# A change to a kernel

A Trainium2 kernel in raw Bass. Each change is traced through the code before it is run; then its result is given, and at the end why.

## The inputs

From the reference program:

~~~python
D_MODEL = 2048
BATCH = 1
SEQ = 512
DEPTH = 1
DEC_BATCH = 1
DEC_SEQ = 64
PAST_LEN = 128
CHUNK = 64
N_MIXERS = 4
D_MIX = D_MODEL
GROUP_W = D_MIX // N_MIXERS
SSM_HEAD_DIM = 64
SSM_HEADS = GROUP_W // SSM_HEAD_DIM
SSM_GROUPS = 2
SSM_STATE = 128
SSM_CONV = 4
SSM_CONV_DIM = GROUP_W + 2 * SSM_GROUPS * SSM_STATE
HGRN_HEAD_DIM = 128
HGRN_HEADS = GROUP_W // HGRN_HEAD_DIM
HGRN_F_FLOOR = 1e-30
FOX_HEAD_DIM = 64
FOX_HEADS = GROUP_W // FOX_HEAD_DIM
FOX_Q_BLOCK = 128
FOX_F_BIAS_INIT = 2.0
LRU_BLOCKS = 4
LRU_BLOCK_W = GROUP_W // LRU_BLOCKS
LRU_CONV = 4
LRU_C = 8.0
D_FF = -(-8 * D_MODEL // (3 * 256)) * 256
EPS = 1e-6
IN_WIDTHS = (GROUP_W, SSM_CONV_DIM, SSM_HEADS,
             GROUP_W, GROUP_W, GROUP_W, GROUP_W,
             GROUP_W, GROUP_W, GROUP_W, FOX_HEADS, GROUP_W,
             GROUP_W, GROUP_W)
D_IN = sum(IN_WIDTHS)
kernel_name = 'hybrid_ssd_hgrn2_fox_rglru_stream_step'
~~~

The reference program's inputs, by name, type and shape:

~~~text
x_prompt: float32 [1, 512, 2048]
x_sample: float32 [1, 64, 2048]
cache_fox_k: float32 [1, 1, 128, 8, 64]
cache_fox_v: float32 [1, 1, 128, 8, 64]
cache_fox_logf: float32 [1, 1, 128, 8]
state_ssm_conv: float32 [1, 1, 3, 1024]
state_ssm: float32 [1, 1, 8, 128, 64]
state_hgrn: float32 [1, 1, 4, 128, 128]
state_lru_conv: float32 [1, 1, 3, 512]
state_lru: float32 [1, 1, 512]
ln1: float32 [1, 2048]
ln2: float32 [1, 2048]
w_in: float32 [1, 2048, 6672]
w_out: float32 [1, 2048, 2048]
ssm_conv_w: float32 [1, 4, 1024]
ssm_conv_b: float32 [1, 1024]
ssm_dt_bias: float32 [1, 8]
ssm_a_log: float32 [1, 8]
ssm_d: float32 [1, 8]
ssm_norm: float32 [1, 512]
hgrn_lb_logits: float32 [1, 512]
hgrn_norm: float32 [1, 512]
fox_q_norm: float32 [1, 64]
fox_k_norm: float32 [1, 64]
fox_f_bias: float32 [1, 8]
lru_conv_w: float32 [1, 4, 512]
lru_conv_b: float32 [1, 512]
lru_w_r: float32 [1, 4, 128, 128]
lru_b_r: float32 [1, 512]
lru_w_i: float32 [1, 4, 128, 128]
lru_b_i: float32 [1, 512]
lru_lambda: float32 [1, 512]
w_gate: float32 [1, 2048, 5632]
w_up: float32 [1, 2048, 5632]
w_down: float32 [1, 5632, 2048]
~~~

## The kernel

This version passes the check below. Parts that the changes do not touch are left out, as marked.

~~~python
from contextlib import ExitStack
import concourse.bass as bass
from concourse import mybir
ACT = mybir.ActivationFunctionType
ALU = mybir.AluOpType
AX = mybir.AxisListType
F32 = mybir.dt.float32
F32R = mybir.dt.float32r
I8 = mybir.dt.int8
P = 128
D = 2048
KT = D // P
NP_TOK, NS_TOK = 512, 64
TOK = NP_TOK + NS_TOK
HT = TOK // 2
# ... lines 16 to 48 left out
def plan_phase1():
    blocks = [("small", 0, None, 0)]
    for u, (kind, n) in enumerate(UNITS):
# ... lines 52 to 62 left out
    for u, (kind, n) in enumerate(UNITS):
# ... lines 64 to 82 left out
    first = UNITS.index(("lru", 0))
# ... lines 84 to 86 left out
    for part, n, after in lru:
# ... lines 88 to 96 left out
BLOCKS, ORDER, TAIL = plan_phase1()
N1 = len(BLOCKS)
N2 = KT
EVACUATED = {blk[:3]: n + 1 for n, blk in enumerate(BLOCKS)}
Y_TILES, Y_AFTER = [], []
for _kind, _n in UNITS:
# ... lines 103 to 122 stand in the diff
    for v in range(u - 1, max(u - 3, -1), -1):
# ... lines 124 to 134 stand in the diff
def fox_middle(after):
    if after[:2] == ("stage", "fox") and after[3] in FOX_STEPS:
        return after[2], FOX_STEPS[after[3]][0]
    return None
def hybrid_layer(nc, a, o):
# ... lines 140 to 142 left out
    with ctx:
        def fixed(name, shape, dt=F32):
            return ctx.enter_context(nc.sbuf_tensor(name, shape, dt))
        ident = fixed("ident", [P, P])
# ... lines 147 to 150 left out
        def at(offset, name, shape, dt=F32):
            with ExitStack() as stack:
                if offset:
                    stack.enter_context(nc.sbuf_tensor(f"below_{name}", [P, offset // 4], F32))
                return stack.enter_context(nc.sbuf_tensor(name, shape, dt))
# ... lines 156 to 160 left out
        with ExitStack() as r0:
            xT0 = r0.enter_context(nc.sbuf_tensor("xT0", [P, KT, TOK], F32))
            xtok = r0.enter_context(nc.sbuf_tensor("xtok", [P, 5, D], F32))
# ... lines 164 to 171 left out
        with ExitStack() as r1:
            def arena(name, shape, dt=F32):
                return r1.enter_context(nc.sbuf_tensor(name, shape, dt))
# ... lines 175 to 202 left out
            with nc.sbuf_tensor("scratch", [P, 7872], F32) as scratch:
                pass
            with nc.sbuf_tensor("fox_scratch", [P, 5824], F32), nc.sbuf_tensor("fx_ch", [P, 2, 704], F32R) as fx_chs:
# ... lines 206 to 215 left out
        f_raw = [at(i * 178176, f"f_raw{i}", [P, 32 * P]) for i in range(2)]
        s_buf = [at(16384 + i * 4096, f"s_buf{i}", [P, 8 * P]) for i in range(2)]
        f_hi = [at(24576 + i * 8192, f"f_hi{i}", [P, 8 * P], F32R) for i in range(3)]
        f_lo = [at(28672 + i * 8192, f"f_lo{i}", [P, 8 * P], F32R) for i in range(3)]
# ... lines 220 to 236 stand in the diff
        def tiles(ap, u):
            return ap[:, 0:pairs_of(u) * P].rearrange("p (j c) -> p j c", c=P)
        def source(u, p):
            if p in (1, 4):
                return tiles(s_buf[1], u)
            if p == 2:
                return tiles(s_buf[0], u)
            return quadrant(u, *{0: (0, 0), 3: (1, 0), 5: (0, 1), 6: (1, 1)}[p])
# ... lines 245 to 250 stand in the diff
            0, 1, 2, 3, 7, 11, 15, 19, 21, 23, 25, 29, 30)
# ... lines 252 to 278 left out
        pair = [ctx.enter_context(nc.psum_tensor(f"pair{i}", [P, 1024], F32)) for i in range(4)]
        def banks(t, n=HT):
            return t[:, :].rearrange("p (b n) -> p b n", b=2)[:, :, 0:n]
        def two(ap):
            return ap.rearrange("p (b n) -> p b n", b=2)
        def raw_half(n_half):
            block, h = raw[(n_half // 2) % 2], n_half % 2
# ... lines 286 to 298 stand in the diff
        y_done y_stored
# ... lines 300 to 305 left out
        """.split():
# ... lines 307 to 314 stand in the diff
        block = ctx.enter_context(nc.Block())
        class Own:
            def __init__(self, eng, step_name):
                self.eng, self.step_name, self.count = eng, step_name, {}
            def tell(self, ins, name):
                self.count[name] = self.count.get(name, 0) + 1
                ins.then_inc(S[name], 1)
            def mark(self, ins, name):
                self.tell(ins, name)
                self.eng.wait_ge(S[name], self.count[name])
# ... lines 325 to 327 left out
        def _(sp):
            def load_vectors():
# ... lines 330 to 339 left out
                for name, r, j, n in (("ssm_conv_w", R_SCW, 4, 8), ("lru_conv_w", R_LCW, 4, 4)):
                    sp.dma_start(prow(r, j * n), a[name][0].rearrange("j (n p) -> (j n) p", p=P)
                                 ).then_inc(S["prow_loaded"], 16)
                for name, r, j, n in (("state_ssm_conv", R_SCS, 3, 8), ("state_lru_conv", R_LCS, 3, 4)):
                    sp.dma_start(prow(r, j * n), a[name][0, 0].rearrange("j (n p) -> (j n) p", p=P)
                                 ).then_inc(S["prow_loaded"], 16)
                for name, r in (("fox_q_norm", R_QN), ("fox_k_norm", R_KN)):
                    for k in range(2):
                        sp.dma_start(prow(r, 1)[:, 64 * k:64 * k + 64], a[name]).then_inc(S["prow_loaded"], 16)
            for c, (t_0, n) in enumerate(CHUNKS):
# ... lines 350 to 356 stand in the diff
                    sp.wait_ge(S["lo_done"], 2 * n - 2)
                dst = raw[n % 2][:, :].rearrange("p (k c) -> p k c", c=P)
                if kind == "small":
                    sp.dma_start(dst[:, :, 0:64], w_in[:, :, W_CF:W_CF + 64]).then_inc(S["raw0_loaded"], 16)
                    sp.dma_start(dst[:, :, 64:P], w_in[:, :, W_DT:W_DT + 64]).then_inc(S["raw0_loaded"], 16)
                else:
                    c0 = column_of(kind, unit, pt)
# ... lines 364 to 376 left out
            def load_w_out(n):
                sp.wait_ge(S["lo_done"], 2 * n - 2)
                c0 = (n - N1) * P
                sp.dma_start(raw[n % 2][:, :].rearrange("p (k c) -> p k c", c=P), w_out[:, :, c0:c0 + P]
                             ).then_inc(S[f"raw{n % 2}_loaded"], 16)
            w_gate = a["w_gate"][0].rearrange("(k p) c -> p k c", p=P)
            w_up = a["w_up"][0].rearrange("(k p) c -> p k c", p=P)
            def load_unit(u):
                loaded = S[f"f_raw{u % 2}_loaded"]
                if u < UG:
                    dst = f_raw[u % 2][:, :].rearrange("p (k i c) -> p k i c", i=2, c=P)
# ... lines 388 to 420 stand in the diff
            sp.wait_ge(S["oc_stored"], 96)
# ... lines 422 to 429 left out
            sp.wait_ge(S["norm_lo"], KT)
# ... lines 431 to 435 left out
                spill_x(k)
# ... lines 437 to 459 stand in the diff
            own.step(pool.memset(ones[:, :], 1.0))
            own.step(pool.memset(const[:, :], 0.0))
            own.step(pool.memset(const[:, 0:1], EPS))
            own.mark(pool.affine_select(out=ident[:, :], in_=ones[:, :], compare_op=ALU.is_equal, fill=0.0, base=0,
                                        pattern=[[-1, P]], channel_multiplier=1), "ident_made")
            def lo_half(u):
                value, at = u if isinstance(u, tuple) else (u, u)
                pool.wait_ge(S["hi_done"], value + 1)
                src, hi, lo = raw_half(at)
# ... lines 469 to 506 left out
            with pool.Fori(0, whole) as i:
                for j in range(4):
# ... lines 509 to 539 stand in the diff
                return nc.tensor.matmul(out, lhsT, rhs, start=start, stop=stop, **kw)
            def gemm_half(value, at, h, dst, inputs_of=None, middle=None):
                pe.wait_ge(S["lo_done"], value + 1)
                wh, wl = w_hi[at % RING], w_lo[at % RING]
                for k in range(8):
# ... lines 545 to 551 left out
                    first, last = (h == 0 and k == 0), (h == 1 and k == 7)
# ... lines 553 to 561 left out
            def chunk_transposes(dst, src):
                for c, (t_0, n) in enumerate(CHUNKS):
                    m = pe.transpose(dst[0:n, c * P:(c + 1) * P], src[:, t_0:t_0 + n], ident[:, :])
                return m
            pe.wait_ge(S["ident_made"], 1)
            def token_sums(c):
                t_0, n = CHUNKS[c]
# ... lines 569 to 575 stand in the diff
                        pe.wait_ge(S["xt_copied"], i - 5)
                    bank = pair[(i % 6) // 2][:, 512 * (i % 2):512 * (i % 2) + 512]
                    for r in range(4):
                        k = 4 * q + r
                        m = pe.transpose(bank[:, r * n:(r + 1) * n], xtok[0:n, c, k * P:(k + 1) * P], ident[0:n, 0:n])
# ... lines 581 to 791 left out
            for task, after in zip(ORDER, ORDER[1:] + [("end",)]):
# ... lines 793 to 799 left out
                else:
                    _, kind, n, s, u = task
# ... lines 802 to 824 left out
                wout_block(j, j, j == 0)
# ... lines 826 to 881 stand in the diff
                out_step(3, c)
        @block.scalar
        def _(act):
            own = Own(act, "act_step")
            def fn(out, in_, f, **kw):
                return nc.scalar.activation(out, in_, f, **kw)
            def hi_half(value, at):
# ... lines 889 to 892 left out
                if at >= RING:
                    act.wait_ge(S["half_used"], value - 3)
                src, hi, _ = raw_half(at)
                fn(hi, src, ACT.Copy).then_inc(S["hi_done"], 1)
            def squares(out, src, name):
                own.tell(fn(out, src, ACT.Square), name)
            def rstd_of(out, psum, width, name, src_name, count):
                act.wait_ge(S[src_name], count)
# ... lines 901 to 907 stand in the diff
            own.mark(fn(pcol[:, :], pair[2][:, 0:192], ACT.Copy), "pcol_ready")
            hi_half(0, 0)
            hi_half(1, 1)
            for k in range(KT):
# ... lines 912 to 929 left out
            def evacuate(n):
                kind, unit, pt, u = BLOCKS[n]
# ... lines 932 to 942 left out
                slot = {"B": 0, "C": 1, "x0": 2, "x1": 3, "z0": 4, "z1": 5, "q": 0, "f": 1, "i": 2, "g": 3,
# ... lines 944 to 1167 left out
            for task, after in zip(ORDER, ORDER[1:] + [("end",)]):
# ... lines 1169 to 1180 left out
                else:
                    _, kind, n, s, u = task
# ... lines 1183 to 1195 left out
            split_y(range(12, KT))
            def wout_squares(k):
                act.wait_ge(S["x2_done"], k + 1)
                if k >= 2:
# ... lines 1200 to 1206 stand in the diff
                    act.wait_ge(S["s_made"], 4 * u + {1: 2, 2: 1, 3: 3, 4: 4}[p])
                else:
                    act.wait_ge(S[f"f_raw{u % 2}_loaded"], 32 * (u // 2 + 1))
                if s + 2 >= 3:
                    act.wait_ge(S["f_used"], s)
                own.tell(fn(tiles(f_hi[(s + 2) % 3], u), source(u, p), ACT.Copy), "f_hi_done")
            def x_hi_slot(p):
                src = {0: xq[:, B11], 1: gx_t[:, 0], 2: gx_t[:, 4], 3: gx_t[:, 3], 4: xq[:, B22], 5: xq[:, B21],
                       6: gx_t[:, 0]}[p]
                if p >= 4:
                    act.wait_ge(S["in_lo"], {4: 2, 5: 10, 6: 12}[p])
# ... lines 1218 to 1251 stand in the diff
                for h in range(2):
                    n_half = 2 * (N1 + j) + h + 3
                    if n_half < 2 * (N1 + N2):
                        hi_half(n_half, n_half)
                if j == N2 - 1:
                    act.wait_ge(S["norm_lo"], KT)
# ... lines 1258 to 1262 left out
            rstd_of(two(rstd2[:, :]), banks(pair[3]), D, "rstd_ready", "ss_psum", 2)
            for s in range(PRODUCTS):
                if s < 7:
# ... lines 1266 to 1275 stand in the diff
                out_copy(3, c)
            for i in range(4):
                act.wait_ge(S[f"out_stored{i}"], 80)
# ... lines 1279 to 1285 left out
        def _(dve):
            own = Own(dve, "dve_step")
            V = nc.vector
            def tt(out, x, y, op):
                return V.tensor_tensor(out, x, y, op)
# ... lines 1291 to 1297 left out
            for c, (t_0, n) in enumerate(CHUNKS):
                for q in range(4):
                    i = 4 * c + q
                    dve.wait_ge(S["xt_psum"], i + 1)
                    bank = pair[(i % 6) // 2][:, 512 * (i % 2):512 * (i % 2) + 4 * n]
# ... lines 1303 to 1583 left out
            def fox_dve(n, i):
# ... lines 1585 to 1587 left out
                bank = pair[2][:, 512 * (i % 2):512 * (i % 2) + 512]
# ... lines 1589 to 1667 left out
            for task in ORDER:
                if task[0] == "stage":
                    _, kind, n, s, u = task
# ... lines 1671 to 1681 left out
            def add_residual(k):
# ... lines 1683 to 1687 left out
                own.tell(tt(ss2[:, :], ss2[:, :], sq2[k % 2][:, :], ALU.add), "x2_summed")
# ... lines 1689 to 1706 stand in the diff
                             "lo_by_dve")
# ... lines 1708 to 1722 left out
            def x_slot(p):
                t1, t2, t3 = gx_t[:, 4], gx_t[:, 0], gx_t[:, 3]
# ... lines 1725 to 1743 left out
                elif p == 4:
                    dve.wait_ge(S["x_made"], 38)
                    x_combined(t2, xq[:, B21], t2)
                    x_lo_slot(4, xq[:, B22])
                elif p == 5:
# ... lines 1749 to 1828 stand in the diff
            for k in range(4, N2):
# ... lines 1830 to 1833 left out
            for s in range(PRODUCTS):
                if s < 7:
                    x_slot(s)
# ... lines 1837 to 1843 stand in the diff
           (1, 1, 512, 8), (1, 1, 3, 512), (1, 1, 512)]
# ... lines 1845 to 1847 left out
def kernel(**inputs):
# ... lines 1849 to 1853 left out
    for name, value in inputs.items():
        value = np.ascontiguousarray(value)
# ... lines 1856 to 1861 left out
~~~

## The check

Each version is built for the chip and then run in the instruction-level simulator with its race detector on. The run must end, and the outputs must be finite and agree with the reference within bounds. A version can fail by a data race, a semaphore race, a deadlock, NaN or inf, wrong values, a read of memory that it has not written, or a refusal by the build. The simulator fills memory that was never written with NaN and refuses most reads of bytes that still belong to an earlier tile.

## Change 1, to the kernel above

~~~diff
--- before.py
+++ after.py
@@ -103,20 +103,27 @@
     Y_TILES += {"ssd": [2 * _n, 2 * _n + 1], "hgrn": [4 + _n], "fox": [8 + _n], "lru": [12 + _n]}[_kind]
     Y_AFTER.append(len(Y_TILES))
 POS = range(7)
+IN_FIRST = (0, 1, 2, 3, 4, 5, 6)
+IN_SECOND = (0, 1, 2, 3, 5, 4, 6)
 UG = FF // P
-CHUNK_PAIRS = (5, 5, 4, 4, 4)
-CHUNK_AT = (0, 5, 10, 14, 18)
-NC = len(CHUNK_PAIRS)
 UD = KT // 2
-U_ALL = UG + NC * UD
+FIRST = (0, 0, 1, 2, 4, 6, 9, 10, 11, 12, 13, 15, 18, 19, 20, 21, 22, 24, 30, 30, 30, 30)
+SLOTS = 6
+U_ALL = UG + FIRST[-1] + UD
 LAST_C = U_ALL - UD
 PRODUCTS = 7 * U_ALL
-POOL_LO = (0, 5)
-DVE_LO = (1, 2, 3, 4, 6)
-def chunk_of(u):
-    return (u - UG) // UD
+PLACE = (0, 4, 3, 5, 1, 2, 6)
+def at_step(s):
+    u, i = divmod(s, 7)
+    return u, (IN_FIRST if u < UG else IN_SECOND)[i]
+def step_of(u, p):
+    return 7 * u + (IN_FIRST if u < UG else IN_SECOND).index(p)
+def window_of(u):
+    t = u - UG
+    inside = [m for m, f in enumerate(FIRST) if f <= t < f + UD]
+    return inside[0], inside[-1] + 1
 def pairs_of(u):
-    return 8 if u < UG else CHUNK_PAIRS[chunk_of(u)]
+    return 8 if u < UG else window_of(u)[1] - window_of(u)[0]
 def banks_of(u):
     return u % 2 if u < LAST_C else 0
 def before_in_banks(u):
@@ -124,11 +131,9 @@
         if banks_of(v) == banks_of(u):
             return v
     return None
-def chunk_after(u):
-    if u >= UG - 1 and (u - (UG - 1)) % UD == 0 and u < LAST_C:
-        return (u - (UG - 1)) // UD
-    return None
-X_BACK = ((0, 1), (1, 1), (2, 2), (2, 2), (3, 4), (3, 4), (3, 4), (3, 4))
+def read_of(u, k):
+    t = u - UG
+    return ("banks_copied", UG + 4 * t + k) if t < UD else ("u_evac", 5 * UG + UD + 4 * (t - UD) + k)
 OUT_AT = {7 * (LAST_C + 2 * q + 2) + 2 * c + 2: (q, c) for q in range(3) for c in range(5)}
 FOX_ITEMS = [(_hh, 4) for _hh in range(2)] + [(_hh, _tb) for _tb in range(4) for _hh in range(2)]
 FOX_STEPS = {s: (2 * s - 8, 2 * s - 7) for s in range(4, 9)}
@@ -220,17 +225,23 @@
         gx_hi = at(49152, "gx_hi", [P, 7, 8, HT], F32R)
         gx_lo = at(113664, "gx_lo", [P, 7, 8, HT], F32R)
         gx_t = at(113664, "gx_t", [P, 7, 8, HT])
-        glu = [at(194560 + i * 2304, f"glu{i}", [P, TOK]) for i in range(2)]
-        up = at(199168, "up", [P, TOK])
-        p1_sb, u2_sb, q5_sb = [at(201472 + i * 1152, f"pre{i}", [P, HT]) for i in range(3)]
-        t_sb = at(204928, "t_sb", [P, 4, HT])
-        stage = [at(209536 + i * 5760, f"stage{i}", [P, 5, HT]) for i in range(2)]
-        dx_hi = [at(113664 - (p + 1) * 5760, f"dx_hi{p}", [P, 5, HT], F32R) for p in POS]
-        dx_lo = [at(178176 - (p + 1) * 5760, f"dx_lo{p}", [P, 5, HT], F32R) for p in POS]
-        xT = [at(49152 + i * 64512, f"xT_half{i}", [P, 8, TOK]) for i in range(2)]
-        y_tok = [at(209536 + i * 2048, f"y_tok{i}", [P, 512]) for i in range(4)]
-        def xT_tile(k):
-            return xT[k // 8][:, k % 8, :]
+        glu_t = at(194560, "glu_t", [P, 8, HT])
+        glu_lo = at(194560 + 1152, "glu_lo", [P, 7, HT], F32R)
+        up = at(203776, "up", [P, 2, HT])
+        p1_sb, u2_sb, q5_sb = [at(206080 + i * 1152, f"pre{i}", [P, HT]) for i in range(3)]
+        glu_hi = at(209536, "glu_hi", [P, 7, HT], F32R)
+        places = [113664 - (i + 1) * 8064 for i in range(8)] + [194496 + i * 8064 for i in range(3)]
+        places = [(places[0], 168960)] + [(places[2 * i - 1], places[2 * i]) for i in range(1, SLOTS)]
+        dx_hi = [at(hi, f"dx_hi{i}", [P, 7, HT], F32R) for i, (hi, lo) in enumerate(places)]
+        dx_lo = [at(lo, f"dx_lo{i}", [P, 7, HT], F32R) for i, (hi, lo) in enumerate(places)]
+        acc = [at(113664 + v * 6912, f"acc{v}", [P, 6, HT]) for v in range(UD)]
+        x_back = at(218688, "x_back", [P, 4, HT])
+        y_tok = [at((12288 if i < 2 else 190400) + i % 2 * 2048, f"y_tok{i}", [P, 512]) for i in range(4)]
+        def y_tile(k):
+            return acc[k // 2][:, k % 2 * 2:k % 2 * 2 + 2, :].rearrange("p t n -> p (t n)")
+        def glu(u, t=None):
+            g = u % 2 * 2
+            return glu_t[:, g:g + 2, :] if t is None else glu_t[:, g + 1 - t, :]
         def quadrant(u, i, h):
             n = pairs_of(u)
             return f_raw[u % 2][:, 0:4 * n * P].rearrange("p (h j i c) -> p h j i c", h=2, i=2, c=P)[:, h, :, i, :]
@@ -245,6 +256,8 @@
         def psum_of(u, which):
             t = pair[2 * banks_of(u) + which // 2]
             return t[:, 512 * (which % 2):512 * (which % 2) + HT]
+        def psum_two(u, which):
+            return banks(pair[2 * banks_of(u) + which // 2])
         X, Y, Z, W = range(4)
         BANK_OF = (X, Y, Z, W, Z, X, W)
         C_BIAS, C_SGN, C_A, C_LS8, C_NLS8, C_LB, C_1MLB, C_NM, C_RS, C_RI, C_T, C_QN, C_SD = (
@@ -286,13 +299,13 @@
             src = block[:, h * 8 * P:(h + 1) * 8 * P].rearrange("p (k c) -> p k c", k=8)
             return src, *[w[n_half % RING][:, :].rearrange("p (k c) -> p k c", k=8) for w in (w_hi, w_lo)]
         xT_dram = nc.dram_tensor("xT_spill", [KT, P, TOK], F32, kind="Internal").ap()
-        glu_dram = nc.dram_tensor("glu_spill", [UG // 2, 7, P, HT], F32, kind="Internal").ap()
+        glu_dram = nc.dram_tensor("glu_spill", [UG // 2, 2, P, 7, HT], F32, kind="Internal").ap()
         mixed_dram = nc.dram_tensor("mixed_spill", [KT, P, TOK], F32, kind="Internal").ap()
         S = {}
         for name in """
         dve_step act_step pool_step
         ident_made consts_made raw0_loaded raw1_loaded hi_done lo_done half_used evac_done
-        x_loaded0 x_loaded1 x_loaded2 x_loaded3 x_loaded4 prow_loaded prow_zeroed pcol_psum pcol_ready
+        rows_loaded0 rows_loaded1 rows_loaded2 rows_loaded3 rows_loaded4 rows_loaded5 prow_loaded prow_zeroed pcol_psum pcol_ready
         xt_psum xt_copied xt_spilled x_squared ss_psum rstd_ready norm_t norm_hi norm_lo h_lo_even h_lo_odd
         cols_set bias_loaded cache_loaded lru_w_loaded ssm_in_loaded hgrn_in_loaded
         sm_abs sm_exp sm_a sm_arg_ready sm_rows_ready sm_past_psum sm_tr sm_col sm_tot sm_tot_psum sm_etot sm_fox sm_fox2 logf_out
@@ -307,8 +320,8 @@
             S[name] = ctx.enter_context(nc.semaphore(name))
         for name in """
         y_loaded xT_loaded0 xT_loaded x2_done x2_squared x2_summed
-        f_raw0_loaded f_raw1_loaded s_made f_hi_done lo_by_pool lo_by_dve f_used p1_ready u_evac x_taken
-        x_made in_hi in_lo glu_ready t_made glu_spilled stage0_loaded stage1_loaded x_added
+        f_raw0_loaded f_raw1_loaded s_made f_hi_done lo_by_dve f_used banks_copied u_evac x_taken
+        x_made in_hi in_lo glu_ready t_made glu_spilled y_ready
         out_psum out_copied0 out_copied1 out_stored0 out_stored1 out_stored2 out_stored3
         """.split():
             S[name] = ctx.enter_context(nc.semaphore(name))
@@ -350,7 +363,7 @@
                 if c == 3:
                     load_vectors()
                 src = a["x_prompt"][0, t_0:t_0 + n, :] if c < 4 else a["x_sample"][0]
-                sp.dma_start(xtok[0:n, c, :], src).then_inc(S[f"x_loaded{c}"], 16)
+                sp.dma_start(xtok[0:n, c, :], src).then_inc(S[f"rows_loaded{c}"], 16)
             w_in = a["w_in"][0].rearrange("(k p) c -> p k c", p=P)
             for n, (kind, unit, pt, u) in enumerate(BLOCKS):
                 if n >= 2:
@@ -388,33 +401,36 @@
                     for i, w in enumerate((w_gate, w_up)):
                         sp.dma_start(dst[:, :, i, :], w[:, :, u * P:(u + 1) * P]).then_inc(loaded, 16)
                 else:
-                    n, j0, c0 = pairs_of(u), CHUNK_AT[chunk_of(u)], (u - UG) % UD * 2 * P
-                    dst = f_raw[u % 2][:, 0:4 * n * P].rearrange("p (h j c) -> p h j c", h=2, c=2 * P)
-                    src = a["w_down"][0][2 * j0 * P:2 * (j0 + n) * P, c0:c0 + 2 * P].rearrange(
-                        "(j h p) c -> h p j c", h=2, p=P)
+                    (j0, j1), c0 = window_of(u), (u - UG) % UD * 2 * P
+                    dst = f_raw[u % 2][:, 0:4 * (j1 - j0) * P].rearrange("p (h j c) -> p h j c", h=2, c=2 * P)
+                    src = a["w_down"][0][2 * j0 * P:2 * j1 * P, c0:c0 + 2 * P].rearrange("(j h p) c -> h p j c", h=2, p=P)
                     for h in range(2):
                         sp.dma_start(dst[:, h], src[h]).then_inc(loaded, 16)
             def next_unit(u):
-                sp.wait_ge(S["lo_by_pool"], 2 * u + 2)
-                sp.wait_ge(S["lo_by_dve"], 5 * u + 5)
+                sp.wait_ge(S["lo_by_dve"], 7 * u + 7)
                 if u + 2 < U_ALL:
                     load_unit(u + 2)
             def spill_x(k):
                 sp.wait_ge(S["x2_done"], k + 1)
                 sp.dma_start(xT_dram[k].rearrange("p (t n) -> p t n", t=2), x_tile(k)).then_inc(S["xt_spilled"], 16)
             def spill_glu(j):
-                sp.wait_ge(S["t_made"], 4 * j + 4)
-                for dst, src in ((glu_dram[j, 0], glu[0][:, 0:HT]), (glu_dram[j, 4], glu[1][:, HT:TOK]),
-                                 (glu_dram[j, 5], glu[1][:, 0:HT]), (glu_dram[j, 6], t_sb[:, 3, :]),
-                                 (glu_dram[j, 1:4].rearrange("q p n -> p q n"), t_sb[:, 0:3, :])):
-                    sp.dma_start(dst, src).then_inc(S["glu_spilled"], 16)
-            def load_stage(c, p):
-                i, j0, n = 7 * c + p, CHUNK_AT[c], CHUNK_PAIRS[c]
-                sp.wait_ge(S["glu_spilled"], 80 * (j0 + n))
-                if i >= 2:
-                    sp.wait_ge(S["in_lo"], 14 + i - 1)
-                sp.dma_start(stage[i % 2][:, 0:n, :], glu_dram[j0:j0 + n, p].rearrange("j p n -> p j n")
-                             ).then_inc(S[f"stage{i % 2}_loaded"], 16)
+                sp.wait_ge(S["in_hi"], 14 + j + 1)
+                sp.dma_start(glu_dram[j, 0], glu_hi[:, :, :].bitcast(F32)).then_inc(S["glu_spilled"], 16)
+                sp.wait_ge(S["in_lo"], 14 + j + 1)
+                sp.dma_start(glu_dram[j, 1], glu_lo[:, :, :].bitcast(F32)).then_inc(S["glu_spilled"], 16)
+            def load_pair(m):
+                if m < SLOTS:
+                    sp.wait_ge(S["f_used"], 7 * (UG - 1) + min(2 * m + 1, 7))
+                    sp.wait_ge(S["glu_spilled"], 32 * (m + 1 if m < 4 else UG // 2))
+                else:
+                    sp.wait_ge(S["f_used"], 7 * (UG + FIRST[m - SLOTS] + UD))
+                for i, dst in enumerate((dx_hi, dx_lo)):
+                    sp.dma_start(dst[m % SLOTS][:, :, :].bitcast(F32), glu_dram[m, i]).then_inc(S[f"rows_loaded{m % SLOTS}"], 16)
+            def load_x(v):
+                if v > 0:
+                    sp.wait_ge(S["x_made"], 40 + v)
+                sp.dma_start(x_back[:, :, :].rearrange("p (k t) n -> p k (t n)", k=2),
+                             xT_dram[2 * v:2 * v + 2].rearrange("k p t -> p k t")).then_inc(S["xT_loaded"], 16)
             load_w_out(N1)
             load_w_out(N1 + 1)
             sp.wait_ge(S["y_done"], 16)
@@ -437,23 +453,23 @@
             sp.wait_ge(S["half_used"], 2 * (N1 + N2))
             load_unit(1)
             for u in range(U_ALL):
-                c = chunk_after(u)
-                if c is None:
-                    next_unit(u)
-                else:
-                    for p in range(5):
-                        load_stage(c, p)
-                    next_unit(u)
-                    load_stage(c, 5)
-                    load_stage(c, 6)
+                if u == UG - 1:
+                    load_pair(0)
+                    load_pair(1)
+                next_unit(u)
+                if u == UG - 1:
+                    load_pair(2)
+                    load_pair(3)
                 if u < UG and u % 2 == 1:
                     spill_glu(u // 2)
-                if u == UG - 1:
-                    sp.wait_ge(S["f_used"], 7 * UG)
-                    for m in range(KT // 2):
-                        sp.dma_start(xT[m // 4][:, 2 * m % 8:2 * m % 8 + 2, :],
-                                     xT_dram[2 * m:2 * m + 2].rearrange("k p t -> p k t")
-                                     ).then_inc(S[f"x_loaded{X_BACK[m][0]}"], 16)
+                if u == UG:
+                    load_pair(4)
+                    load_pair(5)
+                for m in range(SLOTS, UG // 2):
+                    if UG + FIRST[m - SLOTS] + UD - 1 == u:
+                        load_pair(m)
+                if 0 <= u - UG - 2 * UD + 1 < UD:
+                    load_x(u - UG - 2 * UD + 1)
         @block.gpsimd
         def _(pool):
             own = Own(pool, "pool_step")
@@ -509,31 +525,6 @@
                     lo_half((i * 4 + (done + j), done + j))
             for u in range(done + whole * 4, before):
                 lo_half(u)
-            def lo_ahead(s):
-                u, p = divmod(s + 2, 7)
-                if p in POOL_LO and u < U_ALL:
-                    pool.wait_ge(S["f_hi_done"], s + 3)
-                    slot = (s + 2) % 3
-                    pool.tensor_tensor(tiles(f_lo[slot], u), source(u, p), tiles(f_hi[slot], u).bitcast(F32),
-                                       ALU.subtract).then_inc(S["lo_by_pool"], 1)
-            def combine_glu(j):
-                pool.wait_ge(S["glu_ready"], 2 * j + 2)
-                if j > 0:
-                    pool.wait_ge(S["glu_spilled"], 80 * j)
-                b11, b12 = glu[0][:, 0:HT], glu[0][:, HT:TOK]
-                b21, b22 = glu[1][:, 0:HT], glu[1][:, HT:TOK]
-                t2, t1, t3, t4 = [t_sb[:, i, :] for i in range(4)]
-                pool.tensor_tensor(t1, b12, b11, ALU.subtract).then_inc(S["t_made"], 1)
-                pool.tensor_tensor(t3, b22, b12, ALU.subtract).then_inc(S["t_made"], 1)
-                pool.wait_ge(S["t_made"], 4 * j + 1)
-                pool.tensor_tensor(t2, b22, t1, ALU.subtract).then_inc(S["t_made"], 1)
-                pool.wait_ge(S["t_made"], 4 * j + 3)
-                pool.tensor_tensor(t4, b21, t2, ALU.subtract).then_inc(S["t_made"], 1)
-            for s in range(-2, PRODUCTS):
-                lo_ahead(s)
-                u, p = divmod(s, 7)
-                if p == 1 and 2 <= u <= UG and u % 2 == 0:
-                    combine_glu(u // 2 - 1)
         @block.tensor
         def _(pe):
             def mm(out, lhsT, rhs, start=True, stop=True, **kw):
@@ -569,7 +560,7 @@
                 pe.wait_ge(S["x_squared"], c + 1)
                 return mm(pair[3][:, t_0:t_0 + n], ss_tok[0:n, c:c + 1].to_broadcast([n, P]), ident[0:n, 0:n])
             for c, (t_0, n) in enumerate(CHUNKS):
-                pe.wait_ge(S[f"x_loaded{c}"], 16)
+                pe.wait_ge(S[f"rows_loaded{c}"], 16)
                 for q in range(4):
                     i = 4 * c + q
                     if i >= 6:
@@ -826,56 +817,62 @@
             pe.wait_ge(S["x2_summed"], N2)
             pe.wait_ge(S["x2_done"], N2)
             sum_over_partitions(pair[3], ss2, ones).then_inc(S["ss_psum"], 1)
-            def product(u, p):
-                s, n, v = 7 * u + p, pairs_of(u), before_in_banks(u)
-                if v is not None:
+            def product(s):
+                u, p = at_step(s)
+                n, v = pairs_of(u), before_in_banks(u)
+                if v is not None and v < UG:
                     if p == 0:
                         pe.wait_ge(S["x_taken"], v + 1)
                     elif p < 4:
                         pe.wait_ge(S["u_evac"], 5 * v + (1, 4, 5)[p - 1])
-                if p == 4:
-                    pe.wait_ge(S["u_evac"], 5 * u + 2)
-                elif p == 5:
-                    pe.wait_ge(S["p1_ready"], u + 1)
-                elif p == 6:
-                    pe.wait_ge(S["u_evac"], 5 * u + 3)
+                elif v is not None and p < 4:
+                    name, value = read_of(v, 3 if p < 2 else 4)
+                    pe.wait_ge(S[name], value)
+                    if p == 1 and v < UG + UD:
+                        pe.wait_ge(S["u_evac"], 5 * UG + v - UG + 1)
+                if u < UG:
+                    if p == 4:
+                        pe.wait_ge(S["u_evac"], 5 * u + 2)
+                    elif p == 5:
+                        pe.wait_ge(S["banks_copied"], u + 1)
+                    elif p == 6:
+                        pe.wait_ge(S["u_evac"], 5 * u + 3)
+                elif p > 3:
+                    name, value = read_of(u, 1 if p == 5 else 2)
+                    pe.wait_ge(S[name], value)
                 if u == 1 and p == 2:
                     pe.wait_ge(S["rstd_ready"], 2)
-                if u < UG:
-                    x_hi, x_lo = gx_hi[:, 6 - p], gx_lo[:, 6 - p]
-                else:
-                    x_hi, x_lo = dx_hi[p], dx_lo[p]
-                    if (u - UG) % UD == 0:
-                        pe.wait_ge(S["in_lo"], 14 + 7 * chunk_of(u) + p + 1)
-                if p in POOL_LO:
-                    pe.wait_ge(S["lo_by_pool"], 2 * u + POOL_LO.index(p) + 1)
-                else:
-                    pe.wait_ge(S["lo_by_dve"], 5 * u + DVE_LO.index(p) + 1)
+                pe.wait_ge(S["lo_by_dve"], s + 1)
                 wh, wl, dst = f_hi[s % 3], f_lo[s % 3], psum_of(u, BANK_OF[p])
                 for j in range(n):
                     if u == 0 and j % 4 == 0:
                         pe.wait_ge(S["in_lo"], 2 * p + j // 4 + 1)
+                    if u < UG:
+                        x_hi, x_lo = gx_hi[:, 6 - p, j, :], gx_lo[:, 6 - p, j, :]
+                    else:
+                        m = window_of(u)[0] + j
+                        if p == 0 and FIRST[m] == u - UG:
+                            pe.wait_ge(S[f"rows_loaded{m % SLOTS}"], (16 if m % SLOTS < 5 else 0) + 32 * (m // SLOTS + 1))
+                        x_hi, x_lo = dx_hi[m % SLOTS][:, PLACE[p], :], dx_lo[m % SLOTS][:, PLACE[p], :]
                     for q, (w, x) in enumerate(((wh, x_hi), (wh, x_lo), (wl, x_hi))):
-                        m = mm(dst, w[:, j * P:(j + 1) * P], x[:, j, :], p < 4 and j == 0 and q == 0,
+                        m = mm(dst, w[:, j * P:(j + 1) * P], x, p < 4 and j == 0 and q == 0,
                                j == n - 1 and q == 2, skip_group_check=p > 3)
                 m.then_inc(S["f_used"], 1)
             def out_step(q, c):
                 i = 5 * q + c
                 t_0, n = CHUNKS[c]
-                pe.wait_ge(S["x_added"], 3 * (LAST_C - UG + 2 * q + 2))
-                pe.wait_ge(S["x_taken"], LAST_C + 2 * q + 2)
+                pe.wait_ge(S["y_ready"], 3 * (2 * q + 2))
                 if i == 0:
-                    v = max(u for u in range(LAST_C) if u % 2 == 1)
-                    pe.wait_ge(S["u_evac"], 5 * v + 5)
-                    pe.wait_ge(S["x_taken"], v + 1)
+                    name, value = read_of(max(u for u in range(LAST_C) if u % 2 == 1), 4)
+                    pe.wait_ge(S[name], value)
                 if i >= 4:
                     pe.wait_ge(S[f"out_copied{i % 2}"], i // 2 - 1)
                 bank = pair[2 + i % 4 // 2][0:n, 512 * (i % 2):512 * (i % 2) + 512]
                 for f in range(4):
-                    m = pe.transpose(bank[:, f * P:(f + 1) * P], xT_tile(4 * q + f)[:, t_0:t_0 + n], ident[:, :])
+                    m = pe.transpose(bank[:, f * P:(f + 1) * P], y_tile(4 * q + f)[:, t_0:t_0 + n], ident[:, :])
                 m.then_inc(S["out_psum"], 1)
             for s in range(PRODUCTS):
-                product(*divmod(s, 7))
+                product(s)
                 if s in OUT_AT:
                     out_step(*OUT_AT[s])
             for c in range(5):
@@ -901,7 +898,7 @@
                 own.step(fn(out, psum, ACT.Ln, scale=1.0 / width, bias=eps_col))
                 own.mark(fn(out, out, ACT.Exp, scale=-0.5), name)
             for c, (t_0, n) in enumerate(CHUNKS):
-                act.wait_ge(S[f"x_loaded{c}"], 16)
+                act.wait_ge(S[f"rows_loaded{c}"], 16)
                 own.mark(fn(sq0[0:n, :], xtok[0:n, c, :], ACT.Square, accum_out=ss_tok[0:n, c:c + 1]), "x_squared")
             rstd_of(rstd0, pair[3][:, 0:TOK], D, "rstd_ready", "ss_psum", 1)
             act.wait_ge(S["pcol_psum"], 1)
@@ -1200,7 +1197,7 @@
                     act.wait_ge(S["x2_summed"], k - 1)
                 own.tell(fn(two(sq2[k % 2][:, :]), x_tile(k), ACT.Square), "x2_squared")
             def hi_ahead(s):
-                u, p = divmod(s + 2, 7)
+                u, p = at_step(s + 2)
                 if u >= U_ALL:
                     return
                 if p in (1, 2, 3, 4):
@@ -1218,34 +1215,47 @@
                 for b in range(2):
                     act.wait_ge(S["x_made"], {0: 4 * b + 4, 1: 27 + b, 2: 17 + b, 3: 29 + b, 4: 26, 5: 38, 6: 39 + b}[p])
                     own.tell(fn(gx_hi[:, 6 - p, 4 * b:4 * b + 4, :], src[:, 4 * b:4 * b + 4, :], ACT.Copy), "in_hi")
-            def d_hi_slot(c, p, u):
-                i, n = 7 * c + p, CHUNK_PAIRS[c]
-                act.wait_ge(S[f"stage{i % 2}_loaded"], 16 * (i // 2 + 1))
-                act.wait_ge(S["f_used"], 7 * u + p + 1)
-                own.tell(fn(dx_hi[p][:, 0:n, :], stage[i % 2][:, 0:n, :], ACT.Copy), "in_hi")
+            def glu_hi_of(j):
+                act.wait_ge(S["t_made"], 4 * j + 4)
+                if j > 0:
+                    act.wait_ge(S["glu_spilled"], 32 * j)
+                own.tell(fn(glu_hi[:, :, :], glu_t[:, 1:8, :], ACT.Copy), "in_hi")
             def evacuate_unit(u, p):
                 if p == 0:
                     act.wait_ge(S["f_used"], 7 * u + 1)
                     if u > 0:
                         act.wait_ge(S["u_evac"], 5 * u - 4)
-                    own.tell(fn(p1_sb[:, :], psum_of(u, X), ACT.Copy), "p1_ready")
-                elif p == 5 and u < UG:
+                    own.tell(fn(p1_sb[:, :], psum_of(u, X), ACT.Copy), "banks_copied")
+                elif p == 5:
                     act.wait_ge(S["f_used"], 7 * u + 6)
                     if u >= 2:
-                        act.wait_ge(S["glu_spilled"], 80 * (u // 2))
-                    fn(glu[u % 2][:, 0:HT], psum_of(u, X), ACT.Silu)
+                        act.wait_ge(S["glu_spilled"], 32 * (u // 2))
+                    fn(glu(u, 0), psum_of(u, X), ACT.Silu)
                     act.wait_ge(S["u_evac"], 5 * u + 4)
-                    own.tell(fn(glu[u % 2][:, HT:TOK], glu[u % 2][:, HT:TOK], ACT.Silu), "x_taken")
+                    own.tell(fn(glu(u, 1), glu(u, 1), ACT.Silu), "x_taken")
+            def first_visit(u, p):
+                dst = acc[u - UG]
+                if p in (0, 3, 5, 6):
+                    act.wait_ge(S["f_used"], step_of(u, p) + 1)
+                    if p == 0:
+                        copied = fn(dst[:, 4, :], psum_of(u, X), ACT.Copy)
+                    elif p == 3:
+                        copied = fn(dst[:, 3:6:2, :], psum_two(u, Z), ACT.Copy)
+                    elif p == 5:
+                        copied = fn(dst[:, 0, :], psum_of(u, X), ACT.Copy)
+                    else:
+                        copied = fn(dst[:, 1:3, :], psum_two(u, Z), ACT.Copy)
+                    own.tell(copied, "banks_copied")
             def out_copy(q, c):
                 i = 5 * q + c
                 t_0, n = CHUNKS[c]
-                if i % 2 == 1:
+                if i % 2 == 1 or q < 3:
                     act.wait_ge(S["out_psum"], i + 1)
                     if i >= 4:
                         act.wait_ge(S[f"out_stored{i % 4}"], 16 * (i // 4))
-                    own.mark(fn(y_tok[i % 4][0:n, :], pair[2 + i % 4 // 2][0:n, 512:1024], ACT.Copy), "out_copied1")
-                else:
-                    act.wait_ge(S["out_copied0"], i // 2 + 1)
+                    fn(y_tok[i % 4][0:n, :], pair[2 + i % 4 // 2][0:n, 512 * (i % 2):512 * (i % 2) + 512], ACT.Copy
+                       ).then_inc(S[f"out_copied{i % 2}"], 1)
+                act.wait_ge(S[f"out_copied{i % 2}"], i // 2 + 1)
                 dst = o_yp[0, t_0:t_0 + n, :] if c < 4 else o_ys[0]
                 act.dma_start(dst[:, 512 * q:512 * q + 512], y_tok[i % 4][0:n, :]).then_inc(S[f"out_stored{i % 4}"], 16)
             for j in range(N2):
@@ -1266,10 +1276,13 @@
                     x_hi_slot(s)
                 hi_ahead(s)
                 if s > 0:
-                    u, p = divmod(s - 1, 7)
-                    evacuate_unit(u, p)
-                    if chunk_after(u) is not None:
-                        d_hi_slot(chunk_after(u), p, u)
+                    u, p = at_step(s - 1)
+                    if u < UG:
+                        evacuate_unit(u, p)
+                    elif u < UG + UD:
+                        first_visit(u, p)
+                if s % 14 == 1 and 0 < s // 14 <= UG // 2:
+                    glu_hi_of(s // 14 - 1)
                 if s - 1 in OUT_AT:
                     out_copy(*OUT_AT[s - 1])
             for c in range(5):
@@ -1689,18 +1702,24 @@
             def combine(u, which):
                 if which == 0:
                     dve.wait_ge(S[f"f_raw{u % 2}_loaded"], 32 * (u // 2 + 1))
+                    if u > UG:
+                        dve.wait_ge(S["lo_by_dve"], step_of(u - 1, 2) + 1)
                     own.tell(tt(source(u, 2), quadrant(u, 1, 0), quadrant(u, 1, 1), ALU.add), "s_made")
                 elif which == 1:
                     dve.wait_ge(S["s_made"], 4 * u + 1)
+                    if u > UG:
+                        dve.wait_ge(S["lo_by_dve"], step_of(u - 1, 4) + 1)
                     own.tell(tt(source(u, 1), source(u, 2), quadrant(u, 0, 0), ALU.subtract), "s_made")
                 elif which == 2:
                     own.tell(tt(source(u, 3), quadrant(u, 0, 0), quadrant(u, 1, 0), ALU.subtract), "s_made")
                 else:
                     dve.wait_ge(S["s_made"], 4 * u + 2)
+                    if u >= UG:
+                        dve.wait_ge(S["lo_by_dve"], step_of(u, 1) + 1)
                     own.tell(tt(source(u, 4), quadrant(u, 0, 1), source(u, 1), ALU.subtract), "s_made")
             def lo_ahead(s):
-                u, p = divmod(s + 2, 7)
-                if p in DVE_LO and 0 <= u < U_ALL:
+                u, p = at_step(s + 2)
+                if s >= -2 and u < U_ALL:
                     dve.wait_ge(S["f_hi_done"], s + 3)
                     slot = (s + 2) % 3
                     own.tell(tt(tiles(f_lo[slot], u), source(u, p), tiles(f_hi[slot], u).bitcast(F32), ALU.subtract),
@@ -1749,80 +1768,106 @@
                     x_lo_slot(5, xq[:, B21])
                 else:
                     x_lo_slot(6, t2)
-            def d_lo_slot(c, p):
-                i, n = 7 * c + p, CHUNK_PAIRS[c]
-                dve.wait_ge(S["in_hi"], 14 + i + 1)
-                own.tell(tt(dx_lo[p][:, 0:n, :], stage[i % 2][:, 0:n, :], dx_hi[p][:, 0:n, :].bitcast(F32), ALU.subtract),
-                         "in_lo")
+            def combine_glu(j):
+                dve.wait_ge(S["glu_ready"], 2 * j + 2)
+                b12, b11, b22, b21, t1, t2, t3, t4 = [glu_t[:, i, :] for i in range(8)]
+                own.tell(tt(t1, b12, b11, ALU.subtract), "t_made")
+                own.tell(tt(t3, b22, b12, ALU.subtract), "t_made")
+                dve.wait_ge(S["t_made"], 4 * j + 1)
+                own.tell(tt(t2, b22, t1, ALU.subtract), "t_made")
+                dve.wait_ge(S["t_made"], 4 * j + 3)
+                own.tell(tt(t4, b21, t2, ALU.subtract), "t_made")
+            def glu_lo_of(j):
+                dve.wait_ge(S["in_hi"], 14 + j + 1)
+                own.tell(tt(glu_lo[:, :, :], glu_t[:, 1:8, :], glu_hi[:, :, :].bitcast(F32), ALU.subtract), "in_lo")
             def take(u, p, dst, x):
                 dve.wait_ge(S["f_used"], 7 * u + p + 1)
                 own.tell(tt(dst, x, psum_of(u, BANK_OF[p]), ALU.add), "u_evac")
             def evacuate_unit(u, p):
-                first, second = slice(0, HT), slice(HT, TOK)
-                if u >= UG:
-                    v = (u - UG) % UD
-                    x1, x2 = xT_tile(2 * v), xT_tile(2 * v + 1)
                 if p == 1:
-                    dve.wait_ge(S["p1_ready"], u + 1)
+                    dve.wait_ge(S["banks_copied"], u + 1)
                     take(u, p, u2_sb[:, :], p1_sb[:, :])
                 elif p == 2:
                     dve.wait_ge(S["u_evac"], 5 * u + 1)
                     take(u, p, q5_sb[:, :], u2_sb[:, :])
                 elif p == 3:
                     dve.wait_ge(S["u_evac"], 5 * u + 2)
-                    if 0 < u <= UG:
+                    if u > 0:
                         dve.wait_ge(S["glu_ready"], u)
-                    take(u, p, up[:, second], q5_sb[:, :])
-                    if u >= UG:
-                        dve.wait_ge(S["u_evac"], 5 * u + 3)
-                        if chunk_of(u) == 0:
-                            dve.wait_ge(S[f"x_loaded{X_BACK[v][0]}"], 16 + 16 * X_BACK[v][1])
-                        else:
-                            dve.wait_ge(S["x_added"], 3 * (u - UG - UD) + 3)
-                            dve.wait_ge(S["x_taken"], u - UD + 1)
-                        own.tell(tt(x2[:, second], x2[:, second], up[:, second], ALU.add), "x_added")
+                    take(u, p, up[:, 0, :], q5_sb[:, :])
                 elif p == 4:
-                    if 2 <= u <= UG + 1:
-                        dve.wait_ge(S["glu_spilled"], 80 * (u // 2))
-                    take(u, p, glu[u % 2][:, second], u2_sb[:, :])
-                    if u >= UG:
-                        dve.wait_ge(S["u_evac"], 5 * u + 4)
-                        own.tell(tt(x1[:, second], x1[:, second], glu[u % 2][:, second], ALU.add), "x_added")
-                elif p == 5:
-                    if u >= UG:
-                        dve.wait_ge(S["f_used"], 7 * u + 6)
-                        own.tell(tt(x1[:, first], x1[:, first], psum_of(u, X), ALU.add), "x_taken")
+                    if u >= 2:
+                        dve.wait_ge(S["glu_spilled"], 32 * (u // 2))
+                    take(u, p, glu(u, 1), u2_sb[:, :])
                 elif p == 6:
-                    take(u, p, up[:, first], u2_sb[:, :])
+                    take(u, p, up[:, 1, :], u2_sb[:, :])
                     dve.wait_ge(S["u_evac"], 5 * u + 5)
-                    if u < UG:
-                        dve.wait_ge(S["x_taken"], u + 1)
-                        own.tell(tt(glu[u % 2][:, :], glu[u % 2][:, :], up[:, :], ALU.mult), "glu_ready")
+                    dve.wait_ge(S["x_taken"], u + 1)
+                    own.tell(tt(glu(u), glu(u), up[:, :, :], ALU.mult), "glu_ready")
+            def visit(u, p):
+                t = u - UG
+                s6 = acc[t % UD]
+                if t < UD:
+                    if p == 1:
+                        dve.wait_ge(S["f_used"], step_of(u, p) + 1)
+                        dve.wait_ge(S["banks_copied"], UG + 4 * t + 1)
+                        own.tell(tt(s6[:, 4, :], s6[:, 4, :], psum_of(u, Y), ALU.add), "u_evac")
+                    return
+                if t == UD and p == 0:
+                    dve.wait_ge(S["banks_copied"], UG + 4 * UD)
+                    dve.wait_ge(S["u_evac"], 5 * UG + UD)
+                if UD <= t - UD < 2 * UD and p == 2:
+                    v = t - 2 * UD
+                    dve.wait_ge(S["xT_loaded"], 96 + 16 * (v + 1))
+                    own.tell(tt(s6[:, 0:4, :], s6[:, 0:4, :], x_back[:, :, :], ALU.add), "x_made")
+                if p in (0, 3, 5, 6):
+                    dve.wait_ge(S["f_used"], step_of(u, p) + 1)
+                    if p == 0:
+                        own.tell(tt(s6[:, 4, :], s6[:, 4, :], psum_of(u, X), ALU.add), "u_evac")
+                    elif p == 3:
+                        if UD <= t - UD < 2 * UD:
+                            dve.wait_ge(S["x_made"], 40 + t - 2 * UD + 1)
+                        own.tell(tt(s6[:, 3:6:2, :], s6[:, 3:6:2, :], psum_two(u, Z), ALU.add), "u_evac")
+                    elif p == 5:
+                        dve.wait_ge(S["u_evac"], read_of(u, 1)[1])
+                        own.tell(tt(s6[:, 0:5:4, :], s6[:, 0:5:4, :], psum_two(u, X), ALU.add), "u_evac")
+                        if u >= LAST_C:
+                            dve.wait_ge(S["u_evac"], read_of(u, 3)[1])
+                            own.mark(tt(s6[:, 3, :], s6[:, 3, :], s6[:, 4, :], ALU.add), "y_ready")
+                            own.tell(tt(s6[:, 3, :], s6[:, 3, :], s6[:, 5, :], ALU.add), "y_ready")
                     else:
-                        own.tell(tt(x2[:, first], x2[:, first], up[:, first], ALU.add), "x_added")
+                        own.tell(tt(s6[:, 1:3, :], s6[:, 1:3, :], psum_two(u, Z), ALU.add), "u_evac")
+                        if u >= LAST_C:
+                            dve.wait_ge(S["u_evac"], read_of(u, 4)[1])
+                            own.tell(tt(s6[:, 1:3, :], s6[:, 1:3, :], s6[:, 4:5, :].to_broadcast([P, 2, HT]), ALU.add),
+                                     "y_ready")
             def step(s):
                 if s > 0:
-                    u, p = divmod(s - 1, 7)
-                    evacuate_unit(u, p)
-                u, p = divmod(s, 7)
-                if p in (3, 4, 5):
+                    u, p = at_step(s - 1)
+                    if u < UG:
+                        evacuate_unit(u, p)
+                    else:
+                        visit(u, p)
+                u, i = divmod(s, 7)
+                if i in (3, 4, 5):
                     if u + 1 < U_ALL:
-                        combine(u + 1, p - 3)
-                elif p == 1:
+                        combine(u + 1, i - 3)
+                elif i == 1:
                     combine(u, 3)
                 lo_ahead(s)
-                if s > 0:
-                    u, p = divmod(s - 1, 7)
-                    if chunk_after(u) is not None:
-                        d_lo_slot(chunk_after(u), p)
+                if 0 < s // 14 <= UG // 2:
+                    if s % 14 == 0:
+                        combine_glu(s // 14 - 1)
+                    elif s % 14 == 2:
+                        glu_lo_of(s // 14 - 1)
             def out_copy(q, c):
                 i = 5 * q + c
                 n = CHUNKS[c][1]
-                if i % 2 == 0:
+                if i % 2 == 0 and q == 3:
                     dve.wait_ge(S["out_psum"], i + 1)
                     if i >= 4:
                         dve.wait_ge(S[f"out_stored{i % 4}"], 16 * (i // 4))
-                    own.tell(V.tensor_copy(y_tok[i % 4][0:n, :], pair[2 + i % 4 // 2][0:n, 0:512]), "out_copied0")
+                    V.tensor_copy(y_tok[i % 4][0:n, :], pair[2 + i % 4 // 2][0:n, 0:512]).then_inc(S["out_copied0"], 1)
             for k in range(4):
                 add_residual(k)
             dve.wait_ge(S["xT_loaded"], 96)
@@ -1837,7 +1882,7 @@
                 step(s)
                 if s - 1 in OUT_AT:
                     out_copy(*OUT_AT[s - 1])
-            evacuate_unit(U_ALL - 1, 6)
+            visit(U_ALL - 1, 6)
             for c in range(5):
                 out_copy(3, c)
 _PROMPT = [(1, 1, 3, 1024), (1, 1, 8, 128, 64), (1, 1, 4, 128, 128), (1, 1, 512, 8, 64), (1, 1, 512, 8, 64),
~~~

### Trace

1. Hunks in order.
 - Constants: `IN_SECOND`, `FIRST`, `SLOTS = 6`, `PLACE`, `read_of`; chunk tables and Pool's share of lo go.
 - SBUF: `glu_t`, `glu_lo` (on `glu_t[:,1:8]`), `up`, `pre`, `glu_hi`, `dx_hi/dx_lo` in `places`, `acc`, `x_back`, `y_tok`.
 - PSUM: `psum_two`.
 - `glu_dram` becomes [22,2,P,7,HT].
 - Semaphores: `rows_loaded*`, `banks_copied`, `y_ready`; `lo_by_pool`, `stage*`, `x_added` go.
 - SP: `spill_glu`, `load_pair`, `load_x`, unit loop.
 - Pool: lo and combine removed.
 - PE: `product(s)`, `out_step`.
 - ACT: `glu_hi_of`, `first_visit`, `out_copy`.
 - DVE: waits in `combine`, all of lo, `combine_glu`, `glu_lo_of`, `visit`, `out_copy`.

2. Sizes. With D_FF = 5632, UG = 44, UD = 8, U_ALL = 44+30+8 = 82, LAST_C = 74, PRODUCTS = 574. Windows: t=0 has pairs 0,1; t=13 has 5..10 (six); t=30 has 17..21 (five); t=32 has four. No window exceeds 6, so the slots m%6 stay distinct.

3. Places. Offsets: `glu_t` 194560..203776, `up` to 206080, `pre` to 209536, `glu_hi` to 217600. `places[8..10]` are 194496, 202560 and 210624, ending at 218688, where `x_back` runs to 223296. Does the 64 byte dip into `f_raw1` (to 194560) matter? Down units fill at most 4*6*128*4 = 12288 bytes, to 190464. `y_tok2` at 190400 is used only from t=32, with 8192 byte fills. No clash. The top grows by 2240 bytes over the old 221056; the fixed tensors' sizes are left out, so no total can be formed.

4. Does `load_pair` overwrite live `gx`? Slices are 9216 bytes. Pair 0 sits at 105600 and 168960, in slice 6, read by p=0: wait 301+1. Pair 1 (97536, 89472) touches slices 6,5,4: wait 304, so p=0..2 are done. Pair 2 (81408, 73344) touches 3,2: wait 306. Pair 3 (65280, 57216) reaches slice 0: wait 308. Pairs 4 and 5 cover `glu_t`, `up` and `glu_hi`: wait `glu_spilled` 704, which follows every `in_lo`. `acc` is 113664..168960, first written after f_used 309. Closed.

5. Refills. m=6 waits f_used 7*52, after t=7, first used at t=9; m=11 is freed after t=13, used at t=15; m=17 after t=22, used at t=24; m=21 after t=28, used at t=30. PE waits `(16 if m % SLOTS < 5 else 0) + 32 * (m // SLOTS + 1)`, which counts both DMAs plus the earlier row load. The full count is required, as the Trainium skill's DMA page asks.

6. Order of the seven glu images. The stored order is b11,b22,b21,t1,t2,t3,t4; `PLACE = (0,4,3,5,1,2,6)` gives b11,t2,t1,t3,b22,b21,t4, equal to the old rows. `glu_lo` overwrites `glu_t[1:8]` in place, element on element, after `in_hi`. Unit 2j+2 rewrites `glu_t` only after `glu_spilled` 32*(j+1), on ACT (p=5) and DVE (p=4).

7. Arithmetic of `acc`. P2 goes to [3], P3 to [5], P0+P1 to [4], X to [0], Z and W to [1:3]. Last: [3]+[4]+[5], and [1:3]+[4]. That matches the old u2+P2+P3, u2+Z, u2+W. `x_back` is added once, at t=16..23, p=2; p=3 then waits `x_made` 40+v+1.

8. PSUM banks. A new unit's p=0,1 wait `read_of(v, 3)`, the p=5 read of X,Y; p=2,3 wait `read_of(v, 4)`. For t<8, Y also has `u_evac` 5*UG+t+1. p=5 waits the p=0 read, p=4 and p=6 the p=3 read. Counts in `visit` run p0,p3,p5,p6 = 1..4. The skill's bank collision rule is met.

9. Could the waits cycle? DVE at t=16+v needs `load_x(v)`, issued after `next_unit(59+v)`, needing lo_by_dve 7*(60+v), already reached. A pair load before it waits only on finished products. No cycle.

10. `combine` versus `s_buf`: combine(u+1,1) at i=4 waits lo of p=4 of u; that lo (position 5) was issued at i=3. Closed.

11. `out_copied0`. ACT now does all copies for q<3: `if i % 2 == 1 or q < 3`, incrementing `out_copied{i%2}`. DVE does `if i % 2 == 0 and q == 3`, incrementing `out_copied0` too. So `out_copied0` receives ACT increments for i=0,2,...,14 (values 1..8) and DVE increments for i=16,18 (9,10). Before, DVE alone incremented it. Is DVE's i=16 ordered after ACT's i=14?

12. DVE at i=16 waits `out_psum` 17 and `out_stored0` 16*4 = 64. The second needs the stores of i=0,4,8,12, which ACT issued before the i=14 copy. The first needs PE's step 16, which waits `out_copied0 >= 16//2-1 = 7`, that is i=12; step 15 waits `out_copied1 >= 6`. Neither names i=14.

13. Other paths from ACT's i=14? `OUT_AT` puts q=2, c=4 at s = 7*80+10 = 570, so ACT copies i=14 at s=571, after `hi_ahead(571)`, its last f_hi_done (574). Nothing later that PE or DVE awaits in products 571..573 comes from ACT, since `visit` is DVE's. `y_ready` 24 is DVE's. So the copy of i=14 and the copy of i=16 are unordered.

14. Consequence. ACT's own `act.wait_ge(out_copied0, 8)` before the i=14 store, and PE's wait for 8 at i=18 (which guards i=14's bank), can be met by seven ACT increments plus DVE's i=16. The wait does not identify its increment. On a usual schedule ACT would come first, since PE must do products 571..573 and then steps 15 and 16, yet no wait enforces it.

15. Weighing. Addresses, algebra, refills and bank reuse close on printed lines. The open place is `out_copied0`, incremented by two engines with no order between values 8 and 9 and waited on at 8. The race detector should report this however the timing falls. The forecast is a semaphore race.

Verdict before the run: it fails with a semaphore race (chance of passing: 17 in 100).

### Result

The version failed with a data race.

~~~text
RaceCondition: Single-core race (core 0)
WRITE(acc0) without proper synchronization with prior op READ(acc0) which is PE instruction #18172, but this WRITE is only synchronized with PE instructions through #18171.
Prior Instruction I-20673 :  PE Matmult wait:S[y_ready]>=6 out=[dt.float32@pair2_set+512:[[1024, 128], [1, 128]]] in=[dt.float32@ident_set:[[128, 128], [1, 128]], dt.float32@acc0_set+128:[[1728, 128], [1, 128]]] start_tensor_calc=True stop_tensor_calc=True is_transpose=True tile_size=(128, 128) tile_position=(0, 0) 
Current Instruction I-29569 : DVE TensorTensor wait:S[u_evac]>=325 out=[dt.float32@acc0_set:[[1728, 128], [1152, 2], [1, 288]]] in=[dt.float32@acc0_set:[[1728, 128], [1152, 2], [1, 288]], dt.float32@pair0_set:[[1024, 128], [512, 2], [1, 288]]] op=AluOpType.add  update:S[u_evac]++1
~~~

## Trying a fix

PE's transpose reads `acc0+128` after `y_ready>=6`: `out_step(0, 1)`, f=0. DVE later writes `acc0` images 0 and 4, waiting for `u_evac>=325` = 228+4*24+1: `visit(76, 5)`, t=32. Since `FIRST[-1]` is 30, final visits t=30..37 finish `acc` 6,7,0,1,2,3,4,5. The first six `y_ready` increments mean `acc` 6 and 7, but `y_tile(4 * q + f)` takes 0 and 1. The new `FIRST` set this off. PE's tiles and ACT's output columns must both follow finishing order; waiting for natural order would abandon the interleaved output steps. Steps 11 to 14 rightly find a separate fault: `out_copied0` at 8 can count DVE's i=16 instead of ACT's i=14. DVE therefore has to wait for 8 first.

~~~diff
--- before.py
+++ after.py
@@ -870,5 +870,6 @@
                 bank = pair[2 + i % 4 // 2][0:n, 512 * (i % 2):512 * (i % 2) + 512]
                 for f in range(4):
-                    m = pe.transpose(bank[:, f * P:(f + 1) * P], y_tile(4 * q + f)[:, t_0:t_0 + n], ident[:, :])
+                    k = (FIRST[-1] + 2 * q) % UD * 2 + f
+                    m = pe.transpose(bank[:, f * P:(f + 1) * P], y_tile(k)[:, t_0:t_0 + n], ident[:, :])
                 m.then_inc(S["out_psum"], 1)
             for s in range(PRODUCTS):
@@ -1258,5 +1259,6 @@
                 act.wait_ge(S[f"out_copied{i % 2}"], i // 2 + 1)
                 dst = o_yp[0, t_0:t_0 + n, :] if c < 4 else o_ys[0]
-                act.dma_start(dst[:, 512 * q:512 * q + 512], y_tok[i % 4][0:n, :]).then_inc(S[f"out_stored{i % 4}"], 16)
+                c0 = (FIRST[-1] + 2 * q) % UD * 2 * P
+                act.dma_start(dst[:, c0:c0 + 512], y_tok[i % 4][0:n, :]).then_inc(S[f"out_stored{i % 4}"], 16)
             for j in range(N2):
                 for h in range(2):
@@ -1865,4 +1867,5 @@
                 n = CHUNKS[c][1]
                 if i % 2 == 0 and q == 3:
+                    dve.wait_ge(S["out_copied0"], i // 2)
                     dve.wait_ge(S["out_psum"], i + 1)
                     if i >= 4:
~~~

For q=0..3 the tiles start at 12, 0, 4, 8 and the columns at 1536, 0, 512, 1024, so each `y_ready` count covers the two accumulators read. DVE's waits for 8 and 9 place its increments after the counted ones; ACT's i=14 copy needs only PE's earlier step, so no cycle arises. No space is added. The remaining risk is a late fault or wrong values that the race hid, but the bank, buffer and store counts agree. Chance of passing: 87 in 100.

The patched version passed the check.

The pass confirms tiles, columns and wait as one patch on the simulator; it was not run on a chip, and no hunk was tested alone. It cures both faults, giving up the freedom of DVE's i=16 copy to precede ACT's i=14 copy. "would abandon the interleaved output steps" is false: q=0 and q=1 could wait for 12 and 18 if `OUT_AT` placed each of them 14 products later, and only q=2 would join q=3 after the last product. "needs only PE's earlier step" omits `out_stored2` 48.

## Why change 1 failed

The rule comes from the message: a write must be ordered after an earlier read. Order alone would not suffice here, because the read takes sums that are not finished; blocks q = 0, 1 and 2 are all read early. Before the change, `LAST_C - UG` was 32, a multiple of `UD`, so finishing order and tile order agreed.

The second fault, which no message showed, falls under the rule for counted waits: an increment that a wait did not count, but can count instead of one that it did, must come after the wait or after the increments it counted. Before, DVE alone incremented `out_copied0`.

A chip would be harmed: by the code, it would store incomplete sums.

The trace in hindsight. No step visited `y_tile(4 * q + f)` in `out_step`. Step 7 checked the algebra inside one `acc` and step 13 cited `y_ready` 24, both without asking which `acc` each count stands for. Step 15 then said that addresses and algebra close, which is false. Setting `s6 = acc[t % UD]` beside `FIRST[-1]` = 30 would have shown it.

The numbers in steps 2, 5, 12 and 13 recount correctly. Step 4 lists only slices 3 and 2 for pair 2, but 81408 to 89472 also enters slice 4, which starts at 86016; the wait for 306 covers that slice too, so its conclusion stands.

The second fault of steps 11 to 14 stands in the code of the failing version. Whether the checker would report it was not run, as the data race came first. The patched version does not have it: `out_copied0` still has two sources, but DVE waits for 8 before its i=16 copy, and only ACT can have brought the count there.

To carry over. When a change moves the start of a final pass over buffers indexed modulo their count, work out which buffer each completion count stands for, and compare it with the buffer and the output columns that the consumer uses behind that wait.
